# A change to a kernel

A Trainium2 kernel in raw Bass. Each change is traced through the code before it is run; then its result is given, and at the end why.

## The inputs

From the reference program:

~~~python
D_MODEL = 1024
BATCH = 1
SEQ = 512
DEPTH = 1
DEC_BATCH = 8
DEC_SEQ = 8
PAST_LEN = 512
PAGE_SIZE = 128
NSA_HEADS = 8
NSA_KV_HEADS = 2
NSA_GROUP = NSA_HEADS // NSA_KV_HEADS
HEAD_DIM = 64
CMP_LEN = 32
CMP_STRIDE = 16
CMP_HIDDEN = 4 * HEAD_DIM
SEL_BLOCK = 64
SEL_TOP = 16
WINDOW = 512
WIN_Q_BLOCK = 128
SEL_Q_BLOCK = 64
DN_HEADS = 8
DN_HEAD_DIM = 64
CONV_W = 4
DN_CHUNK = 64
NUM_BUCKETS = 32
MAX_DISTANCE = 128
N_GROUPS = 4
EXPERTS_PER_GROUP = 8
N_EXPERTS = N_GROUPS * EXPERTS_PER_GROUP
TOP_K_IN_GROUP = 2
D_EXPERT = D_MODEL // 4
EPS = 1e-6
NEG_INF = -1e30
F32 = jnp.float32
NSA_Q_DIM = NSA_HEADS * HEAD_DIM
NSA_KV_DIM = NSA_KV_HEADS * HEAD_DIM
DN_DIM = DN_HEADS * DN_HEAD_DIM
DN_CONV_DIM = 3 * DN_DIM
MIX_WIDTH = NSA_Q_DIM + DN_DIM
IN_SPLITS = (NSA_Q_DIM, NSA_KV_DIM, NSA_KV_DIM, NSA_KV_DIM, NSA_KV_DIM, NSA_KV_DIM, NSA_KV_DIM,
             3 * NSA_HEADS, DN_CONV_DIM, DN_HEADS, DN_HEADS, DN_DIM)
IN_DIM = sum(IN_SPLITS)
~~~

The reference program's inputs, by name, type and shape:

~~~text
x_prompt: float32 [1, 512, 1024]
x_sample: float32 [8, 8, 1024]
cache_cmp_k: float32 [1, 40, 128, 2, 64]
cache_cmp_v: float32 [1, 40, 128, 2, 64]
cache_sel_k: float32 [1, 40, 128, 2, 64]
cache_sel_v: float32 [1, 40, 128, 2, 64]
cache_win_k: float32 [1, 8, 512, 2, 64]
cache_win_v: float32 [1, 8, 512, 2, 64]
state_delta: float32 [1, 8, 8, 64, 64]
state_conv: float32 [1, 8, 3, 1536]
page_table: int32 [8, 4]
c_prompt: float32 [1, 1024]
c_sample: float32 [8, 1024]
rel_bias: float32 [32, 8]
w_ada: float32 [1, 1024, 6144]
b_ada: float32 [1, 6144]
norm_mix_g: float32 [1, 1024]
norm_ffn_g: float32 [1, 1024]
w_in: float32 [1, 1024, 3368]
cmp_pos_k: float32 [1, 32, 64]
cmp_w1_k: float32 [1, 2048, 256]
cmp_w2_k: float32 [1, 256, 64]
cmp_pos_v: float32 [1, 32, 64]
cmp_w1_v: float32 [1, 2048, 256]
cmp_w2_v: float32 [1, 256, 64]
conv_w: float32 [1, 4, 1536]
dn_a_log: float32 [1, 8]
dn_dt_bias: float32 [1, 8]
dn_norm_g: float32 [1, 64]
w_out: float32 [1, 1024, 1024]
router_group_w: float32 [1, 1024, 4]
router_group_b: float32 [1, 4]
router_expert_w: float32 [1, 1024, 32]
router_expert_b: float32 [1, 32]
expert_w_gate: float32 [1, 32, 1024, 256]
expert_w_up: float32 [1, 32, 1024, 256]
expert_w_down: float32 [1, 32, 256, 1024]
final_norm_g: float32 [1024]
~~~

## The kernel

This version passes the check below. Parts that the changes do not touch are left out, as marked.

~~~python
from contextlib import ExitStack
import math
import numpy as np
import concourse.bass as bass
from concourse import mybir
F32 = mybir.dt.float32
I32 = mybir.dt.int32
ALU = mybir.AluOpType
ACT = mybir.ActivationFunctionType
AX = mybir.AxisListType.X
P = 128
D = 1024
KD = D // P
SEQ = 512
NB = 8
TS = 8
NTOK = SEQ + NB * TS
TILES = 5
PT = SEQ // P
# ... lines 20 to 22 left out
PAGES = PAST // PAGE
NPOOL = NB * PAGES * 5 // 4
H = 8
KV = 2
G = H // KV
# ... lines 28 to 30 left out
NCMP = (SEQ - CMP_LEN) // CMP_STRIDE + 1
assert NCMP == (LS - CMP_LEN) // CMP_STRIDE + 1
CMP_HIDDEN = 256
BUCKETS = 32
# ... lines 35 to 37 left out
CW = 4
NE = 32
# ... lines 40 to 43 left out
NEG = -1e30
SCALE = HD ** -0.5
IN_DIM = 3368
Q0, KV0, GL0, QKV0, BETA0, GATE0 = 0, 512, 1280, 1304, 2840, 2856
ZA = QKV0 - KV0
ZB = IN_DIM - BETA0
ZW = ZA + ZB
Z_GL, Z_B, Z_A, Z_DG = 768, ZA, ZA + 8, ZA + 16
NSEQ = NB + 1
RB_C = 519
RB_W = 1040
STRIP = 896
VAR = [0] * PT + [1]
ROWS = [P] * PT + [NB * TS]
def bucket_edges():
    half = BUCKETS // 2
    edges, last = [], -1
    for n in range(RB_C + 1):
        b = n if n < half else min(BUCKETS - 1, half + int(math.log(n / half) / math.log(MAXDIST / half) * half + 1e-9))
        if b != last:
            assert b == last + 1
            edges.append(n)
            last = b
    assert len(edges) == BUCKETS
    return edges
class Chain:
    def __init__(self, eng, sem):
        self.eng, self.sem, self.n = eng, sem, 0
    def __call__(self, ins):
        self.n += 1
        ins.then_inc(self.sem, 1)
        self.eng.wait_ge(self.sem, self.n)
class Bufs:
    pass
def spread_rows(eng, m, dst, first, n, done):
    eng.dma_start(dst[:, 0].rearrange("p a d -> p (a d)"), m.mod_dram.ap()[0, first * D:(first + n) * D].partition_broadcast(P)).then_inc(done, 16)
    for b in range(NB):
        eng.dma_start(dst[b * TS:(b + 1) * TS, 1].rearrange("p a d -> p (a d)"),
                      m.mod_dram.ap()[1 + b, first * D:(first + n) * D].partition_broadcast(TS)).then_inc(done, 16)
SPREAD_DMAS = 1 + NB
# ... lines 84 to 96 stand in the diff
    edges = bucket_edges()
    WA = 2 * D
    WB = 4 * D
    HALF = NTOK // 2
    groups = [(KV0, ZA // 2, False), (KV0 + ZA // 2, ZA // 2, False), (BETA0, ZB, False),
              (QKV0, 512, True), (QKV0 + 512, 512, True), (QKV0 + 1024, 512, True), (Q0, 512, True)]
    QG = 6
    slot_dmas = [[], [], []]
    for g in range(len(groups)):
        slot_dmas[g % 3].append(KD * KV if g == QG else 1)
    units = []
    for g, (c, w, chan) in enumerate(groups):
        for i in range(4 if chan else TILES):
            units.append((g, i))
    last_unit = [max(n for n, u in enumerate(units) if u[0] == g) + 1 for g in range(len(groups))]
# ... lines 112 to 120 stand in the diff
            return ctx.enter_context(nc.sbuf_tensor(name, shape, F32))
        wring = tb("wring", [P, 3, KD, ZB])
        hT = tb("hT", [P, KD, NTOK])
        x_last = tb("x_last", [P, D])
        spare = m.raw[:, 1]
        small = tb("small", [P, CONVD])
# ... lines 127 to 129 left out
        cT = tb("cT", [P, KD, NSEQ])
        vecT = tb("vecT", [P, 3 * KD])
        modT = tb("modT", [P, 2, KD, NSEQ])
        ssq = tb("ssq", [P, 3, TILES])
        rbT = tb("rbT", [H, BUCKETS])
        hist = small[0:NB * (CW - 1), :]
        convw = small[32:32 + CW, :]
# ... lines 137 to 148 stand in the diff
        block = ctx.enter_context(nc.Block())
# ... lines 150 to 156 stand in the diff
                else:
                    ch = (g - 3) * 4 + i
                    copy(m.xc[:, ch, CW - 1:CW - 1 + HALF], PS[:, b, 0:HALF])
                    copy(m.xc[:, ch, CW - 1 + HALF:CW - 1 + SEQ], PS[:, b + 1, 0:SEQ - HALF])
                    copy(m.xc[:, ch, CW - 1 + SEQ:].rearrange("p (b j) -> p b j", j=TS + CW - 1)[:, :, CW - 1:],
                         PS[:, b + 1, SEQ - HALF:HALF].rearrange("p (b j) -> p b j", j=TS)).then_inc(done, 1)
            else:
                r = ROWS[i]
                o = (0, ZA // 2, ZA)[g]
                dst = m.z[0:r, i, o:o + w]
                if i == PT:
                    copy(dst[:, 0:w // 2], PS[0:r, b, 0:w // 2])
                    copy(dst[:, w // 2:], PS[r:2 * r, b, 0:w // 2]).then_inc(done, 1)
                    return
                src = PS[0:r, b, 0:w] if w <= 512 else PS[0:r, b:b + 2, 0:w // 2]
# ... lines 172 to 186 stand in the diff
                    sp.wait_ge(z_ps, last_unit[g - 3])
                if g == QG:
                    for k in range(KD):
                        for v in range(KV):
                            sp.dma_start(wring[:, g % 3, k, 0:512].rearrange("p (g v d) -> p g v d", v=KV, g=G)[:, :, v],
                                         wv[:, k, v * G * HD:(v + 1) * G * HD].rearrange("p (g d) -> p g d", g=G)).then_inc(w_in[g % 3], 16)
                else:
# ... lines 194 to 211 stand in the diff
                sp.dma_start(gain2[strip(j), :], t["norm_ffn_g"][0, j * 512:(j + 1) * 512].partition_broadcast(NSEQ)).then_inc(bb_in, 16)
            rest(0)
            rest(1)
            weights(3)
            rest(2)
            rest(3)
            weights(4)
            rest(4)
            rest(5)
            weights(5)
            rest(6)
            rest(7)
            weights(6)
            sp.wait_ge(b_ps, KD)
            sp.wait_ge(pt_in, 16)
            load_pages(nc, sp, 0, NB // 2, m, t["cache_cmp_v"], raw[1], m.raw_in[1])
            sp.wait_ge(b_ok, 6)
            for j in range(4):
                sp.dma_start(m.mod_dram.ap()[:, WA:].rearrange("s (q j n) -> j s q n", j=4, n=512)[j], rowsB[strip(j)]).then_inc(b_out, 16)
# ... lines 231 to 233 left out
        def _(pool):
            link = Chain(pool, pchain)
            link(nc.gpsimd.memset(m.ident[:], 0.0))
            nc.gpsimd.affine_select(out=m.ident[:], in_=m.ident[:], compare_op=ALU.not_equal, fill=1.0, base=0,
                                    pattern=[[-1, P]], channel_multiplier=1).then_inc(ident_ok, 1)
# ... lines 239 to 258 left out
            for c in range(2):
                link(nc.gpsimd.tensor_copy(m.chunk[:, c, :].rearrange("p (a j) -> p a j", j=HD),
                                           m.same[:, 0, c * HD:(c + 1) * HD].unsqueeze(1).to_broadcast([P, 2, HD])))
# ... lines 262 to 269 left out
                link(nc.gpsimd.affine_select(out=u, in_=u, compare_op=ALU.is_ge, fill=0.0, base=2 * w - 1 if l else 0,
                                             pattern=[[2 * w, nb], [0, 2], [0, w]], channel_multiplier=-1))
            for c in range(2):
                r = slice(c * HD, (c + 1) * HD)
                link(nc.gpsimd.tensor_copy(m.levelC[r], level[r, :, r]))
                link(nc.gpsimd.tensor_copy(m.upincC[r], m.upinc[r, :, r]))
# ... lines 276 to 282 stand in the diff
            pool.dma_start(m.rb_rep.ap()[0:P, :], rows[0].partition_broadcast(P)).then_inc(rb_out, 16)
            pool.dma_start(m.rb_rep.ap()[P:P + TS, :], rows[1].partition_broadcast(TS)).then_inc(rb_out, 16)
            pool.wait_ge(b_ps, KD - 1)
            pool.wait_ge(pt_in, 16)
            load_pages(nc, pool, 0, NB, m, t["cache_cmp_k"], raw[0], m.raw_in[0])
            pool.wait_ge(rb_out, 48)
        @block.scalar
        def _(act):
            act.dma_start(crow[0:1, :], t["c_prompt"]).then_inc(c_in, 16)
            act.dma_start(crow[1:NSEQ, :], t["c_sample"]).then_inc(c_in, 16)
            with nc.allow_non_contiguous_dma(reason="256 words, transposed"):
                act.dma_start(rbT[:, :], t["rel_bias"].rearrange("b h -> h b")).then_inc(rb_in, 16)
            act.dma_start(vecs[0:2 * KD, :], t["b_ada"][0, 0:WA].rearrange("(k p) -> k p", p=P)).then_inc(v_in, 16)
# ... lines 296 to 321 stand in the diff
                    evacuate(act, n, nc.scalar.copy, z_a)
                    if n == LAST_A:
                        act.wait_ge(b_ps, KD)
                        act.wait_ge(pt_in, 16)
                        load_pages(nc, act, NB - 2, NB, m, t["cache_cmp_v"], raw[1], m.raw_in[1])
# ... lines 327 to 389 stand in the diff
                    for j in range(4):
                        V.tensor_tensor(rowsB[strip(j)], PS[strip(j), 6:8, :], rowsB[strip(j)], ALU.add).then_inc(b_ok, 1)
                    dve.wait_ge(b_ok, 4)
                    for j in range(2):
                        V.scalar_tensor_tensor(out=rowsB[strip(j), 1, :], in0=rowsB[strip(j), 1, :], scalar=1.0, in1=gain2[strip(j), :],
                                               op0=ALU.add, op1=ALU.mult).then_inc(b_ok, 1)
        @block.tensor
        def _(pe):
            MM = nc.tensor.matmul
# ... lines 399 to 437 stand in the diff
                    pe.wait_ge(hist_ok, 13)
                for q in range(8):
# ... lines 440 to 455 stand in the diff
                        last = MM(PS[:, b + 1, 0:HALF], lhs, hT[:, k, HALF:NTOK], **s)
                    else:
                        r = ROWS[i]
                        lhs = hT[:, k, i * P:i * P + r]
                        if i == PT:
                            MM(PS[0:r, b, 0:w // 2], lhs, wring[:, g % 3, k, 0:w // 2], **s)
                            last = MM(PS[r:2 * r, b, 0:w // 2], lhs, wring[:, g % 3, k, w // 2:w], **s)
                        elif w <= 512:
                            last = MM(PS[0:r, b, 0:w], lhs, wring[:, g % 3, k, 0:w], **s)
                        else:
# ... lines 466 to 479 stand in the diff
NHC = CMP_HIDDEN // P
LP = CMP_LEN // 2
NPAIR = PAST // 2
assert (NCMP - 1) * CMP_STRIDE + CMP_LEN <= PAST
SEL_K, WIN_K = 0, 1
NCOL = NSEQ * NCMP
OCT = CMP_STRIDE // 2
NOCT = NPAIR // OCT
HCOL = NSEQ * NOCT
XS = CW - 1 + SEQ
XW = XS + NB * (TS + CW - 1)
def keep_busy(nc, bank, lhs, rhs, count):
    for _ in range(count):
        nc.tensor.matmul(bank, lhs, rhs, start=True, stop=True)
def load_pages(nc, eng, first, last, m, pool_rows, dst, done):
    with nc.Fori(first, last, engines=[eng.engine]) as b:
        for pg in range(PAGES):
            page = eng.value_load(m.pt[0:1, bass.ds(b * PAGES + pg, 1)], min_val=0, max_val=NPOOL - 1)
            eng.dma_start(dst[:, bass.ds(b * PAGES + pg, 1), :].rearrange("p o n -> p (o n)"),
                          pool_rows[0, bass.ds(page, 1)].rearrange("o p k d -> (o p) (k d)")).then_inc(done, 16)
def load_page_pairs(nc, eng, first, last, m, pools, dsts, done):
    with nc.Fori(first, last, engines=[eng.engine]) as b:
        for pg in range(PAGES):
            page = eng.value_load(m.pt[0:1, bass.ds(b * PAGES + pg, 1)], min_val=0, max_val=NPOOL - 1)
            for pool_rows, dst in zip(pools, dsts):
                eng.dma_start(dst[:, bass.ds(b * PAGES + pg, 1), :].rearrange("p o n -> p (o n)"),
                              pool_rows[0, bass.ds(page, 1)].rearrange("o p k d -> (o p) (k d)")).then_inc(done, 16)
def stage_middle(nc, m, sb, sem, t, outs):
    PS = m.PS
# ... lines 509 to 516 left out
    w_in, p_in, w2_in = [sem(f"c_w_in{s}") for s in range(2)], sem("c_p_in"), sem("c_w2_in")
# ... lines 518 to 523 left out
    nh = NSEQ * (CW - 1)
# ... lines 525 to 529 left out
    with ExitStack() as ctx:
        def tb(name, shape):
            return ctx.enter_context(nc.sbuf_tensor(name, shape, F32))
        acc = tb("acc", [P, 2, XW])
        sq = tb("sq", [P, 2, NPAD])
# ... lines 535 to 560 left out
        def _(sp):
# ... lines 562 to 581 left out
        def _(pool):
# ... lines 583 to 585 left out
            flat = sel.rearrange("p c n -> p (c n)")
# ... lines 587 to 626 left out
        def _(act):
# ... lines 628 to 698 left out
        def _(dve):
# ... lines 700 to 778 left out
        def _(pe):
            MM = nc.tensor.matmul
            def turn_pages(s):
                for n in range(NU):
# ... lines 783 to 788 left out
                    for j in range(4):
                        src = m.z[:, j, s * P:(s + 1) * P] if n == 0 else raw[s][:, (n - 1) * PAGES + j, :]
# ... lines 791 to 800 left out
            def norms(c):
# ... lines 802 to 808 left out
                lhs = selT[:, c // 4, (c % 4) * P:(c % 4 + 1) * P]
# ... lines 810 to 883 left out
def stage_delta(nc, m, sb, sem, t, outs):
    PS = m.PS
    ss_in = sem("ss_in")
    chain, pchain = sem("d_chain"), sem("d_pchain")
    sp_ok, cn_ok, a_ps, b_ps, c_ps = [sem("d_" + x) for x in ("sp_ok", "cn_ok", "a_ps", "b_ps", "c_ps")]
# ... lines 889 to 891 left out
    ws_ps, v_ok, sk_ps, so_ps, s_ok, o_ok, zero_ok = [sem("d_" + x) for x in ("ws_ps", "v_ok", "sk_ps", "so_ps", "s_ok", "o_ok", "zero_ok")]
# ... lines 893 to 914 left out
    bank = lambda i, h: 2 * (i % 2) + h
    half = [slice(0, C), slice(C, P)]
    with ExitStack() as ctx:
        def tb(name, shape):
            return ctx.enter_context(nc.sbuf_tensor(name, shape, F32))
# ... lines 920 to 953 left out
        def _(sp):
# ... lines 955 to 969 left out
        def _(pool):
# ... lines 971 to 1025 left out
        def _(act):
# ... lines 1027 to 1125 left out
        def _(dve):
# ... lines 1127 to 1275 left out
        def _(pe):
# ... lines 1277 to 1328 left out
            def turn(i, l):
                if l:
                    pe.wait_ge(lt_ok, lv(i, l, 1))
                else:
                    pe.wait_ge(y0_ok, i + 1)
                    if i >= 2:
                        pe.wait_ge(lt_ok, lv(i - 2, LAST[i - 2], 1))
                for e in range(2):
                    for x in range(2):
                        last = nc.tensor.transpose(PS[:, bank(i, e), col(x)], Y[:, i % 4, e * HW + x * P:e * HW + (x + 1) * P], m.ident[:, :])
                    last.then_inc(tt_ps, 1)
# ... lines 1340 to 1379 left out
            pair = lambda mm: S[:, mm].rearrange("p e v -> p (e v)")
# ... lines 1381 to 1494 left out
def stage_attention(nc, m, sb, sem, t, outs):
    PS = m.PS
# ... lines 1497 to 1538 left out
    at = lambda p: pieces.index(p)
    last_of = lambda u: at(turn_pieces(u)[-1])
    with ExitStack() as ctx:
        def tb(name, shape):
            return ctx.enter_context(nc.sbuf_tensor(name, shape, F32))
        strip = m.late[:, 0:H * STRIP].rearrange("p (h n) -> p h n", h=H)
# ... lines 1545 to 1565 left out
        def _(sp):
# ... lines 1567 to 1595 left out
        def _(pool):
# ... lines 1597 to 1599 left out
            for v in range(KV):
                q = Qs[rows[v], :, v * G * TS:(v + 1) * G * TS].rearrange("p b (g t) -> p b g t", g=G)
                src = m.qT[rows[v], :, SEQ:].rearrange("p g (b t) -> p b g t", t=TS)
# ... lines 1603 to 1606 left out
            for u in range(NU):
# ... lines 1608 to 1611 left out
                of = gateS[:, a, br:br + 1] if kind == "s" else by_head[:, g::G] if kind == "p" else by_head
# ... lines 1613 to 1619 left out
        def _(act):
# ... lines 1621 to 1635 left out
            def take_turned(u):
                kind, br, a, g = units[u]
                for piece in turn_pieces(u):
                    n, x = at(piece), piece[2]
                    b = PS[:, 4 + n % 2, :]
                    act.wait_ge(pt_ps, n + 1)
                    if u >= 2:
                        act.wait_ge(o_ps, u - 1)
                    if kind == "p":
                        k = KV * P * min(2, a + 1 - 2 * x)
                        nc.scalar.copy(pT(u)[:, x * 4 * P:x * 4 * P + k], b[:, 0:k]).then_inc(pt_a, 1)
                    elif kind == "c":
                        nc.scalar.copy(pT(u)[0:NCMP, x * 4 * P:(x + 1) * 4 * P], b[0:NCMP, :]).then_inc(pt_a, 1)
                    elif br == CMP:
                        nc.scalar.copy(pT(u)[0:NCMP, 0:P], b[0:NCMP, 0:P]).then_inc(pt_a, 1)
                    elif x == 0:
                        nc.scalar.copy(pT(u)[:, 0:4 * P], b).then_inc(pt_a, 1)
                    else:
                        nc.scalar.copy(pT(u)[0:TS, 4 * P:5 * P], b[0:TS, 0:P]).then_inc(pt_a, 1)
# ... lines 1655 to 1674 left out
        def _(dve):
# ... lines 1676 to 1694 left out
            def scores(u):
# ... lines 1696 to 1700 left out
                dst = prob(u)
                c = SEQ - P - a * P
                cmp_keys = lambda base: slice(base + CMP_LEN - 1, base + CMP_LEN + CMP_STRIDE * (NCMP - 1), CMP_STRIDE)
                if kind == "p":
                    if br == SEL and g == 0:
                        dve.wait_ge(strip_in[a if a == 0 else a + 1], 16)
                    src, b, top = PS[:, b0:b0 + 2, 0:w], strip[:, g::G, c:c + w], mx[:, x, 0:KV]
                elif kind == "c":
# ... lines 1709 to 1711 left out
                    src, b, top = PS[:, b0:b0 + 2, 0:G * NCMP].rearrange("p v (g n) -> p v g n", g=G), four(strip[:, :, cmp_keys(c)]), mx[:, x, :]
                else:
                    if u == key_units[0] - 1:
                        dve.wait_ge(bias_in, 16 * 4 * H)
                    src = PS[:, b0:b0 + 2, :].rearrange("p b n -> p (b n)")[:, 0:w]
# ... lines 1717 to 1769 left out
        def _(pe):
# ... lines 1771 to 1774 left out
            def keys(s):
                for piece in key_pieces(s):
# ... lines 1777 to 1786 left out
                    else:
                        for j in range(4):
                            src = m.z[:, j, zc:zc + P] if kind == "kp" else m.pages[:, (SEL_K, WIN_K)[br - 1], (2 * units[u][2] + r) * PAGES + j, :]
# ... lines 1790 to 1821 left out
            def turn(u):
                kind, br, a, g = units[u]
                pe.wait_ge(n_ok, u + 1)
                for piece in turn_pieces(u):
                    n, x = at(piece), piece[2]
                    free(n)
                    bank = PS[:, 4 + n % 2, :]
                    if kind == "p":
                        for j in range(2 * x, min(2 * x + 2, a + 1)):
                            for v in range(KV):
                                q = 2 * (j - 2 * x) + v
                                last = nc.tensor.transpose(bank[:, q * P:(q + 1) * P], prob(u)[:, v, j * P:(j + 1) * P], m.ident[:, :])
                    elif kind == "c":
                        for h in range(G):
                            last = nc.tensor.transpose(bank[0:NCMP, h * P:(h + 1) * P], prob(u)[:, x * G + h, :], m.ident[:, :])
                    elif br == CMP:
                        last = nc.tensor.transpose(bank[0:NCMP, 0:P], prob(u), m.ident[:, :])
                    elif x == 0:
                        for j in range(4):
                            last = nc.tensor.transpose(bank[:, j * P:(j + 1) * P], prob(u)[:, j * P:(j + 1) * P], m.ident[:, :])
                    else:
                        last = nc.tensor.transpose(bank[0:TS, 0:P], prob(u)[:, PAST:LS], m.ident[:, :])
                    last.then_inc(pt_ps, 1)
# ... lines 1845 to 1890 left out
TOPK = 2
NOV = TOPK * NTOK // (T + 1)
NT = NE + NOV
RING = 6
# ... lines 1895 to 1898 left out
ORDER = [x for e in range(NE) for x in [("over", o) for o in range(NOV) if BEFORE[o] == e] + [("base", e)]]
# ... lines 1900 to 1913 left out
def stage_moe(nc, m, sb, sem, t, outs):
    PS = m.PS
    XR = 3
    x_in = [sem(f"r_x_in{i}") for i in range(TILES)]
# ... lines 1918 to 1925 left out
    diag_ok, f_ps, a_ok, sq, rt, o_ok, out_done = [sem("f_" + x) for x in ("diag_ok", "f_ps", "a_ok", "sq", "rt", "o_ok", "out_done")]
# ... lines 1927 to 1929 left out
    with ExitStack() as ctx:
        def tb(name, shape, dt=F32):
            return ctx.enter_context(nc.sbuf_tensor(name, shape, dt))
# ... lines 1933 to 1938 left out
        hT = m.aux[:, 0:2 * D].rearrange("p (s k n) -> p s k n", s=2, n=P)
# ... lines 1940 to 1942 left out
        diag = m.aux[:, 0:TOPK * TILES * P].rearrange("p (c i n) -> p c i n", c=TOPK, n=P)
# ... lines 1944 to 1947 left out
        fg, junk = end[:, 2 * D:3 * D], end[:, 5 * D:6 * D]
# ... lines 1949 to 1951 left out
        spare = m.mixT[:, :, :].rearrange("p c n -> p (c n)")
# ... lines 1953 to 1959 left out
        ssq = tb("ssq_r", [P, 3, TILES])
# ... lines 1961 to 1966 left out
        down, own, cst, emp = tb("down", [P, NE]), tb("own", [P, NE]), tb("cst", [P, NE]), tb("emp", [P, NE])
# ... lines 1968 to 1982 left out
        def _(sp):
            def load_base(n):
                e, done = ORDER[n][1], bw_in[n % RING]
# ... lines 1986 to 2093 left out
            def turn_rows(j):
                r = ROWS[j]
                pe.wait_ge(h_ok, j + 1)
                if j:
                    pe.wait_ge(hT_ok, j)
                for k in range(KD):
                    last = nc.tensor.transpose(PS[:, 4 + k // 4, (k % 4) * P:(k % 4) * P + r], h2[0:r, j, k * P:(k + 1) * P], m.ident[0:r, 0:r])
                last.then_inc(hT_ps, 1)
# ... lines 2102 to 2130 left out
            def turn(n):
                if n >= 2:
                    pe.wait_ge(t_ok, n - 1)
                pe.wait_ge(r_in[n % XR], 16 * (n // XR + 1))
                for c in range(KD):
                    last = nc.tensor.transpose(PS[:, n % 2, c * T:(c + 1) * T], xr[:, n % XR, c * P:(c + 1) * P], m.ident[R, R])
                last.then_inc(t_ps, 1)
# ... lines 2138 to 2430 left out
def build(nc, ins, outs):
    t = ins
    with ExitStack() as ctx:
        def sb(name, shape, dt=F32):
            return ctx.enter_context(nc.sbuf_tensor(name, shape, dt))
        held = []
        def sem(name):
            held.append(nc.alloc_semaphore(name))
            return held[-1]
# ... lines 2440 to 2445 left out
        m.PS = ctx.enter_context(nc.psum_tensor("PS", [P, 8, 512], F32))
# ... lines 2447 to 2450 left out
        m.ident = sb("ident", [P, P])
        m.ones = sb("ones", [P, P])
        m.before = sb("before", [P, P])
        m.eps = sb("eps", [P, 3])
# ... lines 2455 to 2460 left out
        m.pt = sb("pt", [1, NB * PAGES], I32)
# ... lines 2462 to 2466 left out
        with ExitStack() as att:
            m.z = att.enter_context(nc.sbuf_tensor("z", [P, TILES, ZW], F32))
            m.qT = att.enter_context(nc.sbuf_tensor("qT", [P, G, NTOK], F32))
            m.kcT = att.enter_context(nc.sbuf_tensor("kcT", [P, NSEQ * NCMP], F32))
            with ExitStack() as dn:
                m.same = dn.enter_context(nc.sbuf_tensor("same", [P, 2, P], F32))
# ... lines 2473 to 2479 left out
                m.convwT = dn.enter_context(nc.sbuf_tensor("convwT", [P, 12, CW], F32))
                m.xc = dn.enter_context(nc.sbuf_tensor("xc", [P, 12, CW - 1 + SEQ + NB * (TS + CW - 1)], F32))
# ... lines 2482 to 2492 left out
            m.V = att.enter_context(nc.sbuf_tensor("V", [P, 2, NB * PAGES, P], F32))
            m.Vn = att.enter_context(nc.sbuf_tensor("Vn", [TS, 2, NB, P], F32))
            m.biasS = att.enter_context(nc.sbuf_tensor("biasS", [P, 2, LS], F32))
            m.pages = att.enter_context(nc.sbuf_tensor("pages", [P, 2, NB * PAGES, P], F32))
# ... lines 2497 to 2524 left out
~~~

## The check

Each version is built for the chip and then run in the instruction-level simulator with its race detector on. The run must end, and the outputs must be finite and agree with the reference within bounds. A version can fail by a data race, a semaphore race, a deadlock, NaN or inf, wrong values, a read of memory that it has not written, or a refusal by the build. The simulator fills memory that was never written with NaN and refuses most reads of bytes that still belong to an earlier tile.

## Change 1, to the kernel above

~~~diff
--- before.py
+++ after.py
@@ -84,13 +84,14 @@
 def stage_front(nc, m, sb, sem, t, outs):
     PS = m.PS
     c_in, v_in, rb_in = sem("c_in"), sem("v_in"), sem("rb_in")
-    a_in = [sem(f"a_in{k}") for k in range(KD)]
+    a_in = [[sem(f"a_in{c}_{q}") for q in range(KD // 2)] for c in range(2)]
     b_in, bb_in = [sem(f"b_in{k}") for k in range(2)], sem("bb_in")
     ident_ok, const, silu_ok, cT_ps, cT_ok, v_ps, v_ok = sem("ident_ok"), sem("const"), sem("silu_ok"), sem("cT_ps"), sem("cT_ok"), sem("v_ps"), sem("v_ok")
     a_ps, row_v, row_a, modT_ps, modT_ok, b_ps, b_ok, b_out = [sem("m_" + x) for x in ("a_ps", "row_v", "row_a", "modT_ps", "modT_ok", "b_ps", "b_ok", "b_out")]
     rb_ok, rb_out, pchain, masks = sem("rb_ok"), sem("rb_out"), sem("m_pchain"), sem("masks")
-    x_in, sq, rt, rc, xn_ok, xT_ps, hT_a, hT_v = [sem(f"x_in{i}") for i in range(TILES)], sem("sq"), sem("rt"), sem("rc"), sem("xn_ok"), sem("xT_ps"), sem("hT_a"), sem("hT_v")
-    w_in = [sem(f"w_in{i}") for i in range(3)]
+    x_in, sq, rt, rc, dg_ok, xT_ps, hT_a, hT_v = [sem(f"x_in{i}") for i in range(TILES)], sem("sq"), sem("rt"), sem("rc"), sem("dg_ok"), sem("xT_ps"), sem("hT_a"), sem("hT_v")
+    hx_a, hx_v, by_ok = sem("hx_a"), sem("hx_v"), sem("by_ok")
+    w_in, w0_in = [sem(f"w_in{i}") for i in range(3)], sem("w0_in")
     z_ps, z_v, z_a, dch = sem("z_ps"), sem("z_v"), sem("z_a"), sem("p_dch")
     pt_in = sem("pt_in")
     hist_in, hist_ps, hist_ok = sem("hist_in"), sem("hist_ps"), sem("hist_ok")
@@ -112,9 +113,12 @@
     own = ["v" if n % 2 else "a" for n in range(len(units))]
     before = lambda n, e: sum(o == e for o in own[:n + 1])
     LAST_A = max(n for n, u in enumerate(units) if u[0] != QG and own[n] == "a")
-    HIST_AFTER = 1
-    REST_AFTER = [4 + 3 * k for k in range(KD)]
+    bank_of = lambda n: n if n < TILES else 2 * ((n - TILES) % 3)
+    BIAS_AFTER = TILES
+    REST_AFTER = [5, 8, 11, 14, 17, 20, 23, 25]
     ROWS_AFTER = REST_AFTER[-1] + 2
+    KC = KD // 2
+    WC = KC * P
     strip = lambda j: slice(32 * j, 32 * j + NSEQ)
     with ExitStack() as ctx:
         def tb(name, shape):
@@ -137,12 +141,15 @@
         crow = small[64:64 + NSEQ, 0:D]
         vecs = small[96:96 + 3 * KD, 0:P]
         flat = lambda a: a[:, :, :].rearrange("p a b -> p (a b)")
-        junk = flat(hT)[:, 0:D]
-        rowsA = flat(hT)[0:NSEQ, D:D + WA]
         mix = flat(m.mixT)
+        junk = mix[:, 0:D]
+        rowsA = [mix[32:32 + NSEQ, (1 + c) * D:(2 + c) * D] for c in range(2)]
+        diag = flat(m.qT)[:, 0:TILES * P].rearrange("p (i n) -> p i n", n=P)
         rrow = mix[0:H, D:D + 2 * RB_W].rearrange("p (v w) -> p v w", v=2)
         rowsB = mix[:, D + 2 * RB_W:2 * D + 2 * RB_W].rearrange("p (q n) -> p q n", q=2)
-        homes = [flat(m.xc)[:, k * WA:(k + 1) * WA] for k in range(3)] + [flat(m.z)[:, k * WA:(k + 1) * WA] for k in range(3)] + [spare[:, k * WA:(k + 1) * WA] for k in range(2)]
+        pair = lambda a, q: a[:, q * 4 * WC:(q + 1) * 4 * WC].rearrange("p (k w n) -> p k w n", k=2, w=2)
+        homes = [[pair(spare, 0), pair(spare, 1), pair(flat(m.xc), 0), pair(flat(m.xc), 1)],
+                 [pair(flat(m.xc), 2), pair(flat(m.z), 0), pair(flat(m.z), 1), pair(flat(m.z), 2)]]
         slotB = [m.raw[:, 0], spare]
         xt = lambda i: m.raw[:, 0, i * D:(i + 1) * D] if i < PT else x_last[:, :]
         raw = [m.raw[:, s].rearrange("p (j n) -> p j n", n=P) for s in range(2)]
@@ -150,7 +157,7 @@
         def evacuate(eng, n, copy, done):
             g, i = units[n]
             c, w, chan = groups[g]
-            b = 2 * (n % 3)
+            b = bank_of(n)
             if chan:
                 if g == QG:
                     copy(m.qT[:, i, :].rearrange("p (b n) -> p b n", b=2), PS[:, b:b + 2, 0:HALF]).then_inc(done, 1)
@@ -172,15 +179,18 @@
                 if w > 512:
                     dst = dst.rearrange("p (b n) -> p b n", b=2)
                 copy(dst, src).then_inc(done, 1)
-        BANK = [0, 1, 2, 3, 4, 1, 3, 5]
         @block.sync
         def _(sp):
             for i in range(PT):
                 sp.dma_start(xt(i), t["x_prompt"][0, i * P:(i + 1) * P, :]).then_inc(x_in[i], 16)
             sp.dma_start(x_last[0:NB * TS, :], t["x_sample"].rearrange("b j d -> (b j) d")).then_inc(x_in[PT], 16)
-            for k in range(KD):
-                sp.dma_start(homes[k], t["w_ada"][0, k * P:(k + 1) * P, 0:WA]).then_inc(a_in[k], 16)
             wv = t["w_in"][0].rearrange("(k p) n -> p k n", p=P)
+            def first_columns(c):
+                for k in range(KD):
+                    sp.dma_start(homes[c][k // 2][:, k % 2], t["w_ada"][0, k * P:(k + 1) * P, 0:WA].rearrange("p (w n) -> p w n", w=2)[:, :, c * WC:(c + 1) * WC]).then_inc(a_in[c][k // 2], 16)
+            def first_weights(c, done):
+                w = groups[0][1]
+                sp.dma_start(wring[:, 0, c * KC:(c + 1) * KC, 0:w], wv[:, c * KC:(c + 1) * KC, KV0:KV0 + w]).then_inc(done, 16)
             def weights(g):
                 c, w, chan = groups[g]
                 if g >= 3:
@@ -194,18 +204,21 @@
                     sp.dma_start(wring[:, g % 3, :, 0:w], wv[:, :, c:c + w]).then_inc(w_in[g % 3], 16)
             def rest(k):
                 if k == 0:
-                    sp.wait_ge(xT_ps, KD + 1)
+                    sp.wait_ge(xT_ps, TILES)
                 elif k == 1:
                     sp.wait_ge(a_ps, KD)
                 else:
                     sp.wait_ge(b_ps, k - 1)
                 sp.dma_start(slotB[k % 2], t["w_ada"][0, k * P:(k + 1) * P, WA:]).then_inc(b_in[k % 2], 16)
-            sp.dma_start(m.pt[:, :], t["page_table"].rearrange("b p -> (b p)").unsqueeze(0)).then_inc(pt_in, 16)
-            weights(0)
+            first_columns(0)
+            first_weights(0, w0_in)
+            first_columns(1)
+            first_weights(1, w_in[0])
+            sp.dma_start(hist, t["state_conv"][0].rearrange("b j c -> (b j) c")).then_inc(hist_in, 16)
+            sp.dma_start(convw, t["conv_w"][0]).then_inc(hist_in, 16)
             weights(1)
             weights(2)
-            sp.dma_start(hist, t["state_conv"][0].rearrange("b j c -> (b j) c")).then_inc(hist_in, 16)
-            sp.dma_start(convw, t["conv_w"][0]).then_inc(hist_in, 16)
+            sp.dma_start(m.pt[:, :], t["page_table"].rearrange("b p -> (b p)").unsqueeze(0)).then_inc(pt_in, 16)
             for j in range(4):
                 sp.dma_start(rowsB[strip(j)], t["b_ada"][0, WA:].rearrange("(q j n) -> j q n", j=4, n=512)[j].partition_broadcast(NSEQ)).then_inc(bb_in, 16)
             for j in range(2):
@@ -276,7 +289,7 @@
                 link(nc.gpsimd.tensor_copy(m.upnegC[r], upneg[r, :, r]))
                 link(nc.gpsimd.tensor_copy(m.identC[r], m.ident[r, r]))
             pool.wait_ge(rb_ok, 2 * (BUCKETS + 1) + 1)
-            pool.wait_ge(z_ps, 1)
+            pool.wait_ge(z_ps, 2 * TILES)
             pool.dma_start(m.rb_dram.ap().rearrange("v h w -> h v w"), rrow[:, :, :]).then_inc(rb_out, 16)
             pool.wait_ge(rb_out, 16)
             rows = m.rb_dram.ap().rearrange("v h w -> v (h w)")
@@ -296,26 +309,31 @@
             act.dma_start(vecs[2 * KD:3 * KD, :], t["norm_mix_g"][0].rearrange("(k p) -> k p", p=P)).then_inc(v_in, 16)
             act.wait_ge(c_in, 32)
             nc.scalar.activation(crow, crow, ACT.Silu).then_inc(silu_ok, 1)
-            act.wait_ge(dch, 1)
-            for i in range(TILES):
+            act.wait_ge(const, 1)
+            def root_mean(i):
                 r = ROWS[i]
                 act.wait_ge(x_in[i], 16)
                 nc.scalar.activation(junk[0:r, :], xt(i)[0:r], ACT.Square, accum_out=ssq[0:r, 0, i:i + 1]).then_inc(sq, 1)
                 act.wait_ge(sq, i + 1)
-            act.wait_ge(const, 1)
-            nc.scalar.activation(ssq[:, 1, :], ssq[:, 0, :], ACT.Sqrt, scale=1.0 / D, bias=m.eps[:, 0:1]).then_inc(rt, 1)
-            act.wait_ge(rc, 1)
-            for i in range(TILES):
-                r = ROWS[i]
-                nc.scalar.activation(xt(i)[0:r], xt(i)[0:r], ACT.Copy, scale=ssq[0:r, 2, i:i + 1]).then_inc(xn_ok, 1)
-            act.wait_ge(a_ps, KD)
-            for j in range(2, 4):
-                nc.scalar.copy(rowsA[:, j * 512:(j + 1) * 512], PS[strip(j), 6, :]).then_inc(row_a, 1)
-            act.wait_ge(modT_ok, 2)
-            for k in range(0, KD, 2):
-                act.wait_ge(xT_ps, k + 1 if k < 5 else k + 2)
-                nc.scalar.activation(hT[:, k, 0:SEQ], PS[:, BANK[k], :], ACT.Identity, scale=modT[:, 1, k, 0:1], bias=modT[:, 0, k, 0:1]).then_inc(hT_a, 1)
-            act.wait_ge(dch, 3)
+                nc.scalar.activation(ssq[0:r, 1, i:i + 1], ssq[0:r, 0, i:i + 1], ACT.Sqrt, scale=1.0 / D, bias=m.eps[0:r, 0:1]).then_inc(rt, 1)
+            def take_turned(i):
+                act.wait_ge(xT_ps, i + 1)
+                src = PS[:, 2 * (i % 2) + 1, 0:KC * ROWS[i]]
+                nc.scalar.copy(hT[:, KC:KD, i * P:i * P + ROWS[i]], src.rearrange("p (k n) -> p k n", k=KC)).then_inc(hx_a, 1)
+            root_mean(0)
+            for i in range(1, TILES):
+                root_mean(i)
+                take_turned(i - 1)
+            take_turned(PT)
+            for c in range(2):
+                act.wait_ge(a_ps, (c + 1) * KD)
+                for j in range(2, 4):
+                    nc.scalar.copy(rowsA[c][:, j * 256:(j + 1) * 256], PS[strip(j), 5, c * 256:(c + 1) * 256]).then_inc(row_a, 1)
+                act.wait_ge(modT_ok, 2 * c + 2)
+                act.wait_ge(hx_v, TILES)
+                for k in range(c * KC, (c + 1) * KC, 2):
+                    nc.scalar.activation(hT[:, k, 0:SEQ], hT[:, k, 0:SEQ], ACT.Identity, scale=modT[:, 1, k, 0:1], bias=modT[:, 0, k, 0:1]).then_inc(hT_a, 1)
+            act.wait_ge(dch, 1)
             for n, (g, i) in enumerate(units):
                 if own[n] == "a":
                     act.wait_ge(z_ps, n + 1)
@@ -327,63 +345,78 @@
         @block.vector
         def _(dve):
             V = nc.vector
-            V.memset(ssq[:, 0, :], 1.0).then_inc(dch, 1)
             dve.wait_ge(cT_ps, 1)
-            V.tensor_copy(cT[:, :, :], PS[:, 7, 0:KD * NSEQ].rearrange("p (k s) -> p k s", s=NSEQ)).then_inc(cT_ok, 1)
+            V.tensor_copy(cT[:, :, :], PS[:, 6, 0:KD * NSEQ].rearrange("p (k s) -> p k s", s=NSEQ)).then_inc(cT_ok, 1)
+            dve.wait_ge(ident_ok, 1)
+            def scaled_identity(i):
+                r = ROWS[i]
+                dve.wait_ge(rt, i + 1)
+                V.reciprocal(ssq[0:r, 2, i:i + 1], ssq[0:r, 1, i:i + 1]).then_inc(rc, 1)
+                dve.wait_ge(rc, i + 1)
+                V.tensor_scalar(diag[0:r, i, 0:r], m.ident[0:r, 0:r], ssq[0:r, 2, i:i + 1], None, ALU.mult).then_inc(dg_ok, 1)
+            def take_turned(i):
+                dve.wait_ge(xT_ps, i + 1)
+                src = PS[:, 2 * (i % 2), 0:KC * ROWS[i]]
+                V.tensor_copy(hT[:, 0:KC, i * P:i * P + ROWS[i]], src.rearrange("p (k n) -> p k n", k=KC)).then_inc(hx_v, 1)
+            scaled_identity(0)
+            for i in range(1, TILES):
+                scaled_identity(i)
+                take_turned(i - 1)
+            take_turned(PT)
             dve.wait_ge(v_ps, 1)
-            V.tensor_copy(vecT[:, :], PS[:, 4, 0:3 * KD]).then_inc(v_ok, 1)
-            dve.wait_ge(rb_in, 16)
-            bias = Chain(dve, rb_ok)
-            for v in range(2):
-                bias(V.memset(rrow[:, v, :], NEG))
-                for b in range(BUCKETS):
-                    lo = edges[b]
-                    hi = edges[b + 1] if b + 1 < BUCKETS else RB_C + 1
-                    a, z = RB_C - hi + 1, RB_C - lo + 1
-                    V.tensor_copy(rrow[:, v, a:z], rbT[:, b:b + 1].to_broadcast([H, z - a])).then_inc(rb_ok, 1)
-                bias.n += BUCKETS
-                dve.wait_ge(rb_ok, bias.n)
-            bias(V.memset(rrow[:, 1, 0:RB_C - SEQ + 1], NEG))
-            dve.wait_ge(rt, 1)
-            V.reciprocal(ssq[:, 2, :], ssq[:, 1, :]).then_inc(rc, 1)
-            dve.wait_ge(a_ps, KD)
-            for j in range(2):
-                V.tensor_copy(rowsA[:, j * 512:(j + 1) * 512], PS[strip(j), 6, :]).then_inc(row_v, 1)
-            dve.wait_ge(modT_ps, 1)
+            V.tensor_copy(vecT[:, :], PS[:, 6, 256:256 + 3 * KD]).then_inc(v_ok, 1)
             dve.wait_ge(v_ok, 1)
-            both = modT[:, :, :, :].rearrange("p w k s -> p (w k) s")
-            V.tensor_tensor(both, PS[:, 7, 128:128 + 2 * KD * NSEQ].rearrange("p (k s) -> p k s", s=NSEQ),
-                            vecT[:, 0:2 * KD].unsqueeze(2).to_broadcast([P, 2 * KD, NSEQ]), ALU.add).then_inc(modT_ok, 1)
-            dve.wait_ge(modT_ok, 1)
-            V.scalar_tensor_tensor(out=modT[:, 1], in0=modT[:, 1], scalar=1.0, in1=vecT[:, 2 * KD:].unsqueeze(2).to_broadcast([P, KD, NSEQ]),
-                                   op0=ALU.add, op1=ALU.mult).then_inc(modT_ok, 1)
-            dve.wait_ge(modT_ok, 2)
             def prompt(k):
-                dve.wait_ge(xT_ps, k + 1 if k < 5 else k + 2)
-                V.tensor_scalar(hT[:, k, 0:SEQ], PS[:, BANK[k], :], modT[:, 1, k, 0:1], modT[:, 0, k, 0:1], ALU.mult, ALU.add).then_inc(hT_v, 1)
-            prompt(1)
-            prompt(3)
-            dve.wait_ge(xT_ps, 6)
-            by_b = hT[:, :, SEQ:].rearrange("p k (b j) -> p k b j", j=TS)
-            of = lambda w: modT[:, w, :, 1:].unsqueeze(3).to_broadcast([P, KD, NB, TS])
-            V.tensor_tensor(by_b, PS[:, 5, :].rearrange("p (k b j) -> p k b j", k=KD, j=TS), of(1), ALU.mult).then_inc(dch, 1)
-            dve.wait_ge(dch, 2)
-            V.tensor_tensor(by_b, by_b, of(0), ALU.add).then_inc(hT_v, 1)
-            prompt(5)
-            prompt(7)
+                V.tensor_scalar(hT[:, k, 0:SEQ], hT[:, k, 0:SEQ], modT[:, 1, k, 0:1], modT[:, 0, k, 0:1], ALU.mult, ALU.add).then_inc(hT_v, 1)
+            for c in range(2):
+                ks = slice(c * KC, (c + 1) * KC)
+                dve.wait_ge(a_ps, (c + 1) * KD)
+                for j in range(2):
+                    V.tensor_copy(rowsA[c][:, j * 256:(j + 1) * 256], PS[strip(j), 5, c * 256:(c + 1) * 256]).then_inc(row_v, 1)
+                dve.wait_ge(modT_ps, c + 1)
+                V.tensor_tensor(modT[:, :, ks, :], PS[:, 7, c * P:c * P + 2 * KC * NSEQ].rearrange("p (w k s) -> p w k s", w=2, s=NSEQ),
+                                vecT[:, 0:2 * KD].rearrange("p (w k) -> p w k", w=2)[:, :, ks].unsqueeze(3).to_broadcast([P, 2, KC, NSEQ]), ALU.add).then_inc(modT_ok, 1)
+                dve.wait_ge(modT_ok, 2 * c + 1)
+                V.scalar_tensor_tensor(out=modT[:, 1, ks], in0=modT[:, 1, ks], scalar=1.0, in1=vecT[:, 2 * KD:][:, ks].unsqueeze(2).to_broadcast([P, KC, NSEQ]),
+                                       op0=ALU.add, op1=ALU.mult).then_inc(modT_ok, 1)
+                dve.wait_ge(modT_ok, 2 * c + 2)
+                dve.wait_ge(hx_v, TILES)
+                dve.wait_ge(hx_a, TILES)
+                prompt(c * KC + 1)
+                prompt(c * KC + 3)
+                by_b = hT[:, ks, SEQ:].rearrange("p k (b j) -> p k b j", j=TS)
+                of = lambda w: modT[:, w, ks, 1:].unsqueeze(3).to_broadcast([P, KC, NB, TS])
+                V.tensor_tensor(by_b, by_b, of(1), ALU.mult).then_inc(by_ok, 1)
+                dve.wait_ge(by_ok, c + 1)
+                V.tensor_tensor(by_b, by_b, of(0), ALU.add).then_inc(hT_v, 1)
             V.memset(m.z[:, PT, :], 0.0)
             V.memset(m.xc[:, :, 0:CW - 1], 0.0).then_inc(dch, 1)
-            dve.wait_ge(dch, 3)
+            dve.wait_ge(dch, 1)
+            def bias_rows():
+                dve.wait_ge(rb_in, 16)
+                bias = Chain(dve, rb_ok)
+                for v in range(2):
+                    bias(V.memset(rrow[:, v, :], NEG))
+                    for b in range(BUCKETS):
+                        lo = edges[b]
+                        hi = edges[b + 1] if b + 1 < BUCKETS else RB_C + 1
+                        a, z = RB_C - hi + 1, RB_C - lo + 1
+                        V.tensor_copy(rrow[:, v, a:z], rbT[:, b:b + 1].to_broadcast([H, z - a])).then_inc(rb_ok, 1)
+                    bias.n += BUCKETS
+                    dve.wait_ge(rb_ok, bias.n)
+                bias(V.memset(rrow[:, 1, 0:RB_C - SEQ + 1], NEG))
             dve.wait_ge(hist_ps, 1)
             nh = NB * (CW - 1)
             for c in range(12):
                 V.tensor_copy(m.xc[:, c, CW - 1 + SEQ:].rearrange("p (b j) -> p b j", j=TS + CW - 1)[:, :, 0:CW - 1],
                               PS[:, 6, c * nh:(c + 1) * nh].rearrange("p (b j) -> p b j", j=CW - 1)).then_inc(hist_ok, 1)
-            V.tensor_copy(m.convwT[:, :, :], PS[:, 7, 0:12 * CW].rearrange("p (c j) -> p c j", j=CW)).then_inc(hist_ok, 1)
+            V.tensor_copy(m.convwT[:, :, :], PS[:, 5, 0:12 * CW].rearrange("p (c j) -> p c j", j=CW)).then_inc(hist_ok, 1)
             for n, (g, i) in enumerate(units):
                 if own[n] == "v":
                     dve.wait_ge(z_ps, n + 1)
                     evacuate(dve, n, V.tensor_copy, z_v)
+                if n == BIAS_AFTER:
+                    bias_rows()
                 if n == ROWS_AFTER:
                     dve.wait_ge(bb_in, 96)
                     dve.wait_ge(b_ps, KD)
@@ -399,39 +432,75 @@
             pe.wait_ge(silu_ok, 1)
             pe.wait_ge(ident_ok, 1)
             for k in range(KD):
-                last = nc.tensor.transpose(PS[:, 7, k * NSEQ:(k + 1) * NSEQ], crow[:, k * P:(k + 1) * P], m.ident[64:64 + NSEQ, 64:64 + NSEQ])
+                last = nc.tensor.transpose(PS[:, 6, k * NSEQ:(k + 1) * NSEQ], crow[:, k * P:(k + 1) * P], m.ident[64:64 + NSEQ, 64:64 + NSEQ])
             last.then_inc(cT_ps, 1)
-            pe.wait_ge(v_in, 32)
-            nc.tensor.transpose(PS[:, 4, 0:3 * KD], vecs, m.ident[96:96 + 3 * KD, 96:96 + 3 * KD]).then_inc(v_ps, 1)
+            def turn(i):
+                r = ROWS[i]
+                pe.wait_ge(dg_ok, i + 1)
+                if i >= 2:
+                    pe.wait_ge(hx_a, i - 1)
+                    pe.wait_ge(hx_v, i - 1)
+                for k in range(KD):
+                    dst = PS[:, 2 * (i % 2) + k // KC, k % KC * r:(k % KC + 1) * r]
+                    last = MM(dst, xt(i)[0:r, k * P:(k + 1) * P], diag[0:r, i, 0:r], start=True, stop=True)
+                last.then_inc(xT_ps, 1)
+            def first_rows(c, q):
+                pe.wait_ge(a_in[c][q], 32)
+                for x in range(2):
+                    k = 2 * q + x
+                    for j in range(4):
+                        last = MM(PS[strip(j), 5, c * 256:(c + 1) * 256], cT[:, k, :], homes[c][q][:, x, j // 2, j % 2 * 256:(j % 2 + 1) * 256], start=(k == 0), stop=(k == KD - 1))
+                    last.then_inc(a_ps, 1)
+            def turn_rows(c):
+                pe.wait_ge(row_v, 2 * (c + 1))
+                pe.wait_ge(row_a, 2 * (c + 1))
+                for q in range(2 * KC):
+                    last = nc.tensor.transpose(PS[:, 7, c * P + q * NSEQ:c * P + (q + 1) * NSEQ], rowsA[c][:, q * P:(q + 1) * P], m.ident[32:32 + NSEQ, 32:32 + NSEQ])
+                last.then_inc(modT_ps, 1)
+            def first_products(i, c):
+                r, w = ROWS[i], groups[0][1]
+                for k in range(c * KC, (c + 1) * KC):
+                    s = dict(start=(k == 0), stop=(k == KD - 1))
+                    if i == 0:
+                        pe.wait_ge(*((hT_v, 3 * c + 1 + k % KC // 2) if k % 2 else (hT_a, k // 2 + 1)))
+                    elif i == PT and k == c * KC:
+                        pe.wait_ge(hT_v, 3 * (c + 1))
+                    lhs = hT[:, k, i * P:i * P + r]
+                    if i == PT:
+                        MM(PS[0:r, i, 0:w // 2], lhs, wring[:, 0, k, 0:w // 2], **s)
+                        last = MM(PS[r:2 * r, i, 0:w // 2], lhs, wring[:, 0, k, w // 2:w], **s)
+                    else:
+                        last = MM(PS[0:r, i, 0:w], lhs, wring[:, 0, k, 0:w], **s)
+                if c:
+                    last.then_inc(z_ps, 1)
+            for i in range(TILES):
+                turn(i)
+                if i == 0:
+                    pe.wait_ge(v_in, 32)
+                    nc.tensor.transpose(PS[:, 6, 256:256 + 3 * KD], vecs, m.ident[96:96 + 3 * KD, 96:96 + 3 * KD]).then_inc(v_ps, 1)
             pe.wait_ge(cT_ok, 1)
-            def first_rows(k):
-                pe.wait_ge(a_in[k], 16)
-                for j in range(4):
-                    last = MM(PS[strip(j), 6, :], cT[:, k, :], homes[k][:, j * 512:(j + 1) * 512], start=(k == 0), stop=(k == KD - 1))
-                last.then_inc(a_ps, 1)
-            def turn(k):
-                for i in range(PT):
-                    last = nc.tensor.transpose(PS[:, BANK[k], i * P:(i + 1) * P], xt(i)[:, k * P:(k + 1) * P], m.ident[:, :])
-                last.then_inc(xT_ps, 1)
-            for k in range(5):
-                first_rows(k)
-            pe.wait_ge(xn_ok, TILES)
+            for q in range(KD // 2):
+                first_rows(0, q)
+            turn_rows(0)
+            pe.wait_ge(w0_in, 16)
+            pe.wait_ge(hx_a, TILES)
+            pe.wait_ge(hx_v, TILES)
+            for i in range(TILES):
+                first_products(i, 0)
+                if i < KD // 2:
+                    first_rows(1, i)
+            turn_rows(1)
+            nh = NB * (CW - 1)
             pe.wait_ge(v_ok, 1)
-            for k in range(5):
-                turn(k)
-            for k in range(KD):
-                last = nc.tensor.transpose(PS[:, 5, k * NB * TS:(k + 1) * NB * TS], x_last[0:NB * TS, k * P:(k + 1) * P], m.ident[0:NB * TS, 0:NB * TS])
-            last.then_inc(xT_ps, 1)
-            for k in range(5, KD):
-                first_rows(k)
-            pe.wait_ge(row_v, 2)
-            pe.wait_ge(row_a, 2)
-            for q in range(2 * KD):
-                last = nc.tensor.transpose(PS[:, 7, 128 + q * NSEQ:128 + (q + 1) * NSEQ], rowsA[:, q * P:(q + 1) * P], m.ident[0:NSEQ, 0:NSEQ])
-            last.then_inc(modT_ps, 1)
-            for k in range(5, KD):
-                pe.wait_ge(hT_v, k - 4)
-                turn(k)
+            pe.wait_ge(hist_in, 32)
+            for c in range(12):
+                nc.tensor.transpose(PS[:, 6, c * nh:(c + 1) * nh], hist[:, c * P:(c + 1) * P], m.ident[0:nh, 0:nh])
+            for c in range(12):
+                last = nc.tensor.transpose(PS[:, 5, c * CW:(c + 1) * CW], convw[:, c * P:(c + 1) * P], m.ident[32:32 + CW, 32:32 + CW])
+            last.then_inc(hist_ps, 1)
+            pe.wait_ge(w_in[0], 16)
+            for i in range(TILES):
+                first_products(i, 1)
             def rest_rows(k):
                 pe.wait_ge(b_in[k % 2], 16 * (k // 2 + 1))
                 if k == 0:
@@ -440,16 +509,16 @@
                     last = MM(PS[strip(q % 4), 6 + q // 4, :], cT[:, k, :], slotB[k % 2][:, q * 512:(q + 1) * 512], start=(k == 0), stop=(k == KD - 1))
                 last.then_inc(b_ps, 1)
             for n, (g, i) in enumerate(units):
+                if n < TILES:
+                    continue
                 c, w, chan = groups[g]
-                b = 2 * (n % 3)
+                b = bank_of(n)
                 if i == 0:
                     pe.wait_ge(w_in[g % 3], 16 * sum(slot_dmas[g % 3][:g // 3 + 1]))
-                if n >= 3:
-                    pe.wait_ge(z_v if own[n - 3] == "v" else z_a, before(n - 3, own[n - 3]))
+                for x in ((0, 1), (2, 3), (4,))[n - TILES] if n < TILES + 3 else (n - 3,):
+                    pe.wait_ge(z_v if own[x] == "v" else z_a, before(x, own[x]))
                 for k in range(KD):
                     s = dict(start=(k == 0), stop=(k == KD - 1))
-                    if n == 0:
-                        pe.wait_ge(*((hT_v, (0, 1, 0, 2, 0, 4, 0, 5)[k]) if k % 2 else (hT_a, k // 2 + 1)))
                     if chan:
                         lhs = wring[:, g % 3, k, i * P:(i + 1) * P]
                         MM(PS[:, b, 0:HALF], lhs, hT[:, k, 0:HALF], **s)
@@ -466,14 +535,6 @@
                             MM(PS[0:r, b, 0:w // 2], lhs, wring[:, g % 3, k, 0:w // 2], **s)
                             last = MM(PS[0:r, b + 1, 0:w // 2], lhs, wring[:, g % 3, k, w // 2:w], **s)
                 last.then_inc(z_ps, 1)
-                if n == HIST_AFTER:
-                    nh = NB * (CW - 1)
-                    pe.wait_ge(hist_in, 32)
-                    for c in range(12):
-                        nc.tensor.transpose(PS[:, 6, c * nh:(c + 1) * nh], hist[:, c * P:(c + 1) * P], m.ident[0:nh, 0:nh])
-                    for c in range(12):
-                        last = nc.tensor.transpose(PS[:, 7, c * CW:(c + 1) * CW], convw[:, c * P:(c + 1) * P], m.ident[32:32 + CW, 32:32 + CW])
-                    last.then_inc(hist_ps, 1)
                 if n in REST_AFTER:
                     rest_rows(REST_AFTER.index(n))
 NPAD = TILES * P
~~~

### Trace

1. The diff, in order.
- Semaphores: `a_in` becomes 2×4; `xn_ok` is replaced by `dg_ok`; `hx_a`, `hx_v`, `by_ok`, `w0_in` are new.
- Constants: `bank_of` gives banks 0..4 to units 0..4, then 0/2/4. `REST_AFTER` starts at 5.
- Aliases: `junk` and `rowsA` move into `mix`, `diag` into `m.qT`; `homes` is regrouped over `spare`, `m.xc`, `m.z`.
- SP: `w_ada` is loaded in column halves, group 0 weights in k halves; the page table moves later.
- Pool: the wait becomes `z_ps >= 10`.
- ACT and DVE: per-tile norm, PSUM to `hT`, then modulation in place by halves; the bias rows move into the unit loop.
- PE: matmul by `diag` replaces the transposes; `first_products` makes units 0..4 in two halves; the history transposes move earlier.

2. Aliased extents. `pair` takes 2048 words. `spare` holds 32*128 = 4096, exactly two pairs. `m.xc` is 12*603 = 7236 words and needs 6144. `m.z` is 5*1320 = 6600 and needs 6144. `diag` is 640 words of `m.qT`'s 4*576 = 2304. In `mix`, `junk` is 0..1023, `rowsA` is 1024..3071 on partitions 32..40, `rrow` is 1024..3103 on partitions 0..7, and `rowsB` is 3104..4127. All are disjoint. Whether an omitted Pool line uses `mix` or `m.qT` as scratch is not visible.

3. Norm pipeline. ACT squares tile i, waits `sq >= i+1`, and writes the root. DVE waits `rt`, makes the reciprocal, waits `rc`, and writes `diag[0:r, i, 0:r]`. For tile 4, r = 64, and every access to `ssq` uses `0:r`, so dropping the memset of ones exposes no unwritten row. The matmul has lhsT [r,128] and rhs [r,r], giving [128,r], which is the scaled transpose. Four blocks of r ≤ 128 columns fill at most one bank.

4. Can this pipeline deadlock? ACT order: root 0, root 1, take 0, root 2, take 1. DVE order: diag 0, diag 1, take 0, diag 2. PE turn 0 needs only `dg_ok` 1. Turn 2 needs `dg_ok` 3 and `hx_a`, `hx_v` 1, and diag 2 needs root 2, after take 0. Turn 4 needs the takes of tile 2. No cycle. Those `hx` waits also keep PE out of banks 0/1 and 2/3 while they are read. ACT reads the odd bank and DVE the even one.

5. Bank 6. The `vecs` transpose is issued after turn 0 but before `pe.wait_ge(cT_ok, 1)`. Can it write while DVE reads `cT` from bank 6? Turn 0 waits `dg_ok >= 1`. DVE issues that producer after the `cT` copy; the Trainium skill page "VectorE: DVE Perf Modes" says an op with a different start quadrant, or one after the pipeline flush, starts late, but that alone is a start gap. Between the two stand a reciprocal whose completion DVE waits for by `rc`, and the diag op. The DVE queue is strict FIFO, and three or more instructions with a waited completion separate them, so the copy has ended. The later history write has waits on `cT_ok` and `v_ok`.

6. Row products. Each `a_in[c][q]` receives two DMAs and is waited at the full 32. `homes[c][q][:, x, j//2, ...]` gives order (w, half), so `rowsA[c]` column w*512 + (k%4)*128 matches the eight transposes and the (w k s) view. Half 0 lands in bank 5 columns 0..255, half 1 in 256..511. The second group's start clears the bank's bits, but the first group is finished. Its readers are finished too: `turn_rows(0)` waits `row_v` 2 and `row_a` 2. ACT and DVE read bank 5 in different quadrants. The PSUM skill page says different quadrants do not collide.

7. Bank 7. `turn_rows(1)` writes columns 128..199. DVE's read of columns 0..71 precedes `row_v` 3 and 4 on DVE, with its `modT_ok` 1 completion waited in between; PE waits `row_v` 4. Closed.

8. In-place modulation. ACT in half 1 reads `hT[:, 4]` and `hT[:, 6]`, which its own copies wrote, and it waits only `hx_v`. Is this an unordered read after write? `act.wait_ge(modT_ok, 4)` depends on DVE increments issued after DVE passed `hx_a >= TILES`. Also `a_ps` 16 follows PE's `hx_a` wait. The order is established through both. DVE's reads wait both `hx` counts. The two `by_b` steps are separated by `by_ok` c+1.

9. PE's counts. `hT_v` gets three per half: prompt 1, prompt 3, tail. For k = 1, 3, 5, 7 the waits are 1, 2, 4, 5, and tile 4 waits 3 then 6. `hT_a` for k = 0, 2, 4, 6 is 1, 2, 3, 4. All match. `modT` halves are disjoint, so half 1's writes do not meet ACT's reads of half 0.

10. Open accumulation. Units 0..4 stay open in banks 0..4 while other writes go only to 5, 6, 7. Tile 4's two groups sit on partitions 0..63 and 64..127, separate quadrants. Only k = 0 has start. Banks 0..3 are free by `hx_a`, `hx_v` 5.

11. Weights. `w0_in` 16 guards k 0..3, `w_in[0]` 16 guards k 4..7. The next DMA on slot 0, `weights(3)`, waits `z_ps >= 5`, which only the second halves give. The later count for g = 3 stays 32. No in-flight sharing.

12. Unit loop. n = 5 uses bank 0 and waits units 0, 1; n = 6 waits 2, 3; n = 7 waits 4. Group 1 has w = 396, one bank. Bank 5 is first touched at n = 10 (w = 528), after `z_v` for unit 7. Could DVE still read `convwT` from bank 5? Unit 7's evacuation follows those copies, and `rest_rows(0)` at n = 5 already waited `hist_ok` 13, which also frees banks 6 and 7. n = 11 and n = 12 take banks 0/1 and 2/3, whose second banks were released at n = 5 and n = 6.

13. SP order. `rest(0)` waits `xT_ps` 5, which covers the last reader of `raw[:, 0]`. `rest(1)` overwrites `spare` after `a_ps` 8, and `spare` holds only half 0 homes. `rest(2)` waits `b_ps` 1 from n = 5; `weights(4)` waits `z_ps` 10; `rest(4)` waits `b_ps` 3 from n = 11, well before n = 17; `rest(7)` waits `b_ps` 6 from n = 20, before n = 25. DVE at 27 and ACT at 26 get `b_ps` 8 from n = 25. No cycle.

14. Releases of `m.z` and `m.xc`. The DVE memsets follow `a_ps` 16, so all homes are read. ACT evacuates only after `dch` 1, now the only increment. SP's later loads do not touch them.

15. Bias rows. They run on DVE after unit 5; 2*33 + 1 = 67 increments meet Pool's wait. DVE waits there only for `rb_in`. Pool's `z_ps` 10 is met without Pool.

16. Operand legality. The modT add has free dims 2×4×9 and the tail 4×8×8, three each, with one or no PSUM input; SBUF inputs start at partition 0. The transposes of `rowsA` use identity rows 32..40, matching partitions. The Pool engine gets no PSUM operand.

17. Forecast. No fault follows from the printed lines. The riskiest new access is ACT's in-place read of `hT[:, 4:8]`, closed by `modT_ok` 4 after DVE's `hx_a` wait; next is the bank 6 write, closed through `dg_ok`. The residue is Pool scratch in omitted lines and the total of semaphores. A pass is expected.

Verdict before the run: it passes the check (chance of passing: 83 in 100).

### Result

The version passed the check. It also gave the right result on a Trainium2 chip.

## Why change 1 passed

A near version failed with a data race:

~~~text
PsumBankConflict: PSUM bank conflict (core 0): PE WRITE(PS) and the earlier PE WRITE(PS) both use PSUM bank 6, partitions 0-31, and nothing orders them: the earlier instruction is PE instruction #165 and engine PE is only synchronized with PE instructions through #137. PSUM collision: two Tensor Engine matmuls from different row tiles (stationary operands at SBUF partitions 0 and 32, tiling mode 32x128) write the same PSUM bank quadrant (partitions 0-127 and 0-127) without ordering. The PE array runs different row tiles of one tiling mode concurrently; on trn2 this is NRT error 1004 (PSUM_COLLISION) at 4 or more fp32 columns per matmul and silently wrong sums at 1-2 columns.
[cut]
~~~

From that version to this one:

~~~diff
--- before.py
+++ after.py
@@ -411,5 +411,5 @@
                 V.tensor_copy(m.xc[:, c, CW - 1 + SEQ:].rearrange("p (b j) -> p b j", j=TS + CW - 1)[:, :, 0:CW - 1],
                               PS[:, 6, c * nh:(c + 1) * nh].rearrange("p (b j) -> p b j", j=CW - 1)).then_inc(hist_ok, 1)
-            V.tensor_copy(m.convwT[:, :, :], PS[:, 6, 288:288 + 12 * CW].rearrange("p (c j) -> p c j", j=CW)).then_inc(hist_ok, 1)
+            V.tensor_copy(m.convwT[:, :, :], PS[:, 5, 0:12 * CW].rearrange("p (c j) -> p c j", j=CW)).then_inc(hist_ok, 1)
             for n, (g, i) in enumerate(units):
                 if own[n] == "v":
@@ -497,5 +497,5 @@
                 nc.tensor.transpose(PS[:, 6, c * nh:(c + 1) * nh], hist[:, c * P:(c + 1) * P], m.ident[0:nh, 0:nh])
             for c in range(12):
-                last = nc.tensor.transpose(PS[:, 6, 288 + c * CW:288 + (c + 1) * CW], convw[:, c * P:(c + 1) * P], m.ident[32:32 + CW, 32:32 + CW])
+                last = nc.tensor.transpose(PS[:, 5, c * CW:(c + 1) * CW], convw[:, c * P:(c + 1) * P], m.ident[32:32 + CW, 32:32 + CW])
             last.then_inc(hist_ps, 1)
             pe.wait_ge(w_in[0], 16)
~~~

The easiest place to break is the moved history block on PE. `hist` sits on partitions 0 to 23 and `convw` on 32 to 35, so their transposes use row tiles 0 and 32, with no wait between the two loops. The rule, stated by the PSUM page and by the message, is that two TensorE writes from different row tiles of one tiling mode must not meet in one bank and quadrant unordered. Here `hist` writes `PS[:, 6, ...]` and `convw` writes `PS[:, 5, c * CW:(c + 1) * CW]`, so they share no bank, and DVE reads `PS[:, 5, 0:12 * CW]` to match.

The near version put `convw` at `PS[:, 6, 288 + c * CW:...]`. Its columns were disjoint from the 288 of `hist`, which does not help. The message names bank 6 and row tiles 0 and 32; the pair is likely a `convw` transpose against an earlier `hist` one. The old kernel used banks 6 and 7.

The other mixed uses of bank 6 are ordered. `crow` (row 64) and `vecs` (row 96) are separated by `cT_ps`, the DVE copy and `pe.wait_ge(dg_ok, i + 1)`; `vecs` and `hist` by `pe.wait_ge(v_ok, 1)`. Before `convw`, bank 5 is freed by the `row_v` and `row_a` waits of `turn_rows(1)`. The pass also holds on the chip.

The trace in hindsight. The forecast was right, but no step tested row tiles, the risk the near version hit. Steps 5, 6 and 12 covered banks 6 and 5 only for DVE and ACT readers and for cleared bits.

Step 5, "three or more instructions", is false: two, the reciprocal and the `diag` op, stand between copy and signal. Step 8, "it waits only `hx_v`", is false: ACT also waits `a_ps` and `modT_ok`, as the step later uses. Step 15, "DVE waits there only for `rb_in`", is false: `Chain` and the loop also wait `rb_ok`, all on DVE's own increments.

The rest recounts correctly. The pass settles the doubts left in steps 2 and 17 over Pool scratch in omitted lines and the semaphore total.

To carry over. When small transposes are moved or repacked into a shared PSUM bank, list the start partition of each stationary operand: different row tiles of one tiling mode that write the same quadrant need different banks, or a wait or an explicit drain between them, even with disjoint columns.
